# A change to a kernel

A Trainium2 kernel in raw Bass. Each change is traced through the code before it is run; then its result is given, and at the end why.

## The inputs

From the reference program:

~~~python
D_MODEL = 1024
BATCH = 1
SEQ = 256
DEPTH = 2
PLE_DIM = 256
D_FF = 2816
EPS = 1e-6
ROPE_THETA = 10000.0
RET_THETA = 10000.0
N_NORMS = 7
A_HEADS = 4
A_DK = 128
A_DV = 128
A_CHUNK = 64
B_Q_HEADS = 8
B_KV_HEADS = 2
B_HEAD_DIM = 64
B_WINDOW = 128
B_BLOCK = 128
C_HEADS = 4
C_DK = 256
C_DV = 512
C_CHUNK = 128
N_EVEN = (DEPTH + 1) // 2
N_ODD = DEPTH // 2
A_KW = A_HEADS * A_DK
A_VW = A_HEADS * A_DV
B_QW = B_Q_HEADS * B_HEAD_DIM
B_KW = B_KV_HEADS * B_HEAD_DIM
EVEN_SPLITS = [A_KW, 2 * A_KW, 2 * A_KW + A_VW, 2 * A_KW + 2 * A_VW, 2 * A_KW + 2 * A_VW + B_QW,
               2 * A_KW + 2 * A_VW + B_QW + B_KW]
EVEN_IN = 2 * A_KW + 2 * A_VW + B_QW + 2 * B_KW
EVEN_OUT = A_VW + B_QW
C_KW = C_HEADS * C_DK
C_VW = C_HEADS * C_DV
ODD_SPLITS = [C_KW, 2 * C_KW, 2 * C_KW + C_VW]
ODD_IN = 2 * C_KW + 2 * C_VW
ODD_OUT = C_VW
GRID_W = 64
CTX_LEN = 256
N_MIXERS = 3
POOL_WINDOWS = (2, 4, 8, 16)
POOL_GROUPS = 4
POOL_GW = D_MODEL // POOL_GROUPS
HEAD_DIM = 128
def setup_inputs(seed=0):
    out = dict(first_inputs(seed))
    for name, value in second_inputs(seed + 1).items():
        if name != "x":
            out[name + "_2"] = value
    return out
def setup_inputs(seed=0):
    import zlib
    import numpy as np
    out = dict(_drawn_inputs(seed))
    spreads = {}
    factors = {'hgrn_lb': 5.278,
     'ctx_2': 8.0,
     'ada_b_2': 2.848,
     'norm_g_2': 8.0,
     'pool_scale_2': 8.0,
     'attn_q_g_2': 8.0,
     'attn_k_g_2': 8.0,
     'final_g_2': 2.838}
    for name, (base, spread) in spreads.items():
        noise = np.random.default_rng([zlib.crc32(name.encode()), seed]).standard_normal(out[name].shape)
        drawn = base * np.exp(spread * noise) if base else spread * noise
        out[name] = __import__('jax').numpy.asarray(drawn.astype(out[name].dtype))
    for name, factor in factors.items():
        out[name] = (out[name] * factor).astype(out[name].dtype)
    return out
~~~

## The kernel

This version passes the check below. Parts that the changes do not touch are left out, as marked.

~~~python
from contextlib import ExitStack
import numpy as np
import concourse.bass as bass
from concourse import mybir
F32 = mybir.dt.float32
F32R = mybir.dt.float32r
I32 = mybir.dt.int32
ACT = mybir.ActivationFunctionType
ALU = mybir.AluOpType
AX_X = mybir.AxisListType.X
P = 128
D = 1024
KT = D // P
SEQ = 256
MT = SEQ // P
SLAB = 2048
NSLOT = 3
EPS = 1e-6
D_FF = 2816
FFN_STEPS = D_FF // 256
MLP_H = 4096
MLP_STEPS = MLP_H // 512
# ... lines 23 to 65 left out
class Ring:
# ... lines 67 to 71 left out
    def take(self):
        self.next += 1
        return self.back(1)
# ... lines 75 to 80 left out
def build(nc, T, out):
    with ExitStack() as ctx:
        def sb(name, shape, dt=F32):
            return ctx.enter_context(nc.sbuf_tensor(name, shape, dt))
        sems = {}
        def S(name):
            if name not in sems:
                sems[name] = ctx.enter_context(nc.semaphore(name))
            return sems[name]
# ... lines 90 to 92 left out
        h_lat = sb("h_lat", [P, MT, D])
        h_ctx = sb("h_ctx", [P, MT, D])
        xt_hi = sb("xt_hi", [P, KT, SEQ], F32R)
        xt_lo = sb("xt_lo", [P, KT, SEQ], F32R)
        ht_hi = sb("ht_hi", [P, 4, SEQ], F32R)
        ht_lo = sb("ht_lo", [P, 4, SEQ], F32R)
# ... lines 99 to 102 left out
        tmp = sb("tmp", [P, 2048])
        gain = sb("gain", [P, D])
# ... lines 105 to 110 left out
        mod = sb("mod", [P, 2, 2, 2, KT])
        rope_cos = sb("rope_cos", [P, MT, 160])
        rope_sin = sb("rope_sin", [P, MT, 160])
        ssq = sb("ssq", [P, 4, MT])
        rstd = sb("rstd", [P, 4, MT])
# ... lines 116 to 122 stand in the diff
        ident = const[:, C_IDENT:C_TRI]
        def acc(m):
            return ps[:, 2 * m:2 * m + 2, :].rearrange("p b n -> p (b n)")
        def bank(b):
            return ps[:, b, :]
        def region(a, *shape):
            n = int(np.prod(shape))
            names = "abcde"[:len(shape)]
            spec = f"p ({' '.join(names)}) -> p {' '.join(names)}"
            return arena[:, a:a + n].rearrange(spec, **dict(zip(names, shape)))
        def cut(ap, *shape):
            names = "abcde"[:len(shape)]
            spec = f"p ({' '.join(names)}) -> p {' '.join(names)}"
            return ap.rearrange(spec, **dict(zip(names, shape)))
# ... lines 137 to 163 left out
        junk = arena[:, 14336:15360]
# ... lines 165 to 209 left out
        xn_c = region(5632, MT, D)
        xn_l = region(10240, MT, D)
        PAD = 8
        A = region(8192, 2, SEQ + 2 * PAD)
        B = region(8736, 2, SEQ + 2 * PAD)
        C = region(9280, 2, SEQ + 2 * PAD)
# ... lines 216 to 221 stand in the diff
        kT_a = region(2048, 2, 4, SEQ)
        qT_a = cut(tmp[:], 8, SEQ)
        rope_tab = (region(4096, 4, MT, 64), region(9728, 4, MT, 64))
        rope_t = region(5632, 2, 256)
        YCK = region(7680, MT, 512)
# ... lines 227 to 231 left out
        final_g = table[:]
# ... lines 233 to 245 left out
        def _(sp):
            sp.dma_start(const[:, 0:C_TRI], T["const_tab"][:, 0:C_TRI]).then_inc(S("ident_in"), 16)
            sp.dma_start(h_lat[:, 0], T["x"][0, 0:P]).then_inc(S("x_in0"), 16)
            def first_tables():
                sp.dma_start(h_lat[:, 1], T["x"][0, P:2 * P]).then_inc(S("x_in1"), 16)
# ... lines 251 to 253 left out
            ring = Ring()
# ... lines 255 to 308 left out
            def mlp(l):
                w1, w2 = T["mlp_w1_2"][l], T["mlp_w2_2"][l]
                def step(i):
                    load(block4(w1, 0, (i + 1) * 512))
                    load(block4(w1, 1, (i + 1) * 512))
                    load(wide(w2, 4 * i))
                    load(wide(w2, 4 * i + 2))
                load(block4(w1, 0, 0))
                load(block4(w1, 1, 0))
                ring.loop(sp, MLP_STEPS - 1, 4, step)
                load(wide(w2, 4 * MLP_STEPS - 4))
                load(wide(w2, 4 * MLP_STEPS - 2))
            ffn(0, 0)
            sp.dma_start(h_ctx[:], T["ctx_2"][0].rearrange("(m p) d -> p m d", p=P)).then_inc(S("ctx_in"), 16)
# ... lines 323 to 333 left out
                    load(block4(T["attn_w_qkv_2"][0], half, 512 * c))
            for j in range(4):
# ... lines 336 to 344 stand in the diff
            n = {k: 0 for k in ("x", "x2", "epi", "pj", "xn", "mlp")}
            def three(dst, a_hi, a_lo, slot, c0, width, start, stop):
                hi, lo = w_hi[:, slot, c0:c0 + width], w_lo[:, slot, c0:c0 + width]
                pe.matmul(dst, a_hi, hi, start=start, stop=False)
                pe.matmul(dst, a_hi, lo, start=False, stop=False)
                return pe.matmul(dst, a_lo, hi, start=False, stop=stop)
            def slab(slot, uses, half):
                pe.wait_ge(S(f"lo{slot}"), 2 * uses - 1 + half)
# ... lines 353 to 355 left out
            def x_fill(m, b0=6):
                for b in range(2):
                    if n["epi"]:
                        pe.wait_ge(S("h_upd"), 4 * n["epi"] - 3 + 2 * m + b)
# ... lines 360 to 368 left out
            def up_first(out0, sig0):
                f = n["x"]
                slots = (ring.take(), ring.take())
# ... lines 372 to 385 left out
            def up(out0, sig0):
# ... lines 387 to 399 left out
            def add_rows(a_hi, a_lo, k0, first, final, out0=0, sig0="acc0"):
                slot, uses = ring.take()
                for k in range(2):
                    slab(slot, uses, k)
                    for m in range(MT):
# ... lines 405 to 408 left out
                        if final and k == 1 and m == 0:
                            last.then_inc(S(sig0), 1)
                    last.then_inc(S(f"used{slot}"), 1)
            def tile_rows(m, slot, a_hi, a_lo, k0, k, first=False, final=False, b0=None):
                for h in range(2):
                    last = three(bank((2 * m if b0 is None else b0) + h), a_hi[:, k0 + k, m * P:(m + 1) * P],
                                 a_lo[:, k0 + k, m * P:(m + 1) * P], slot, k * 1024 + h * 512, 512, first, final)
                if m:
                    last.then_inc(S(f"used{slot}"), 1)
                return last
            def last_rows(k0, a_hi=xt_hi, a_lo=xt_lo, fill=True):
                slots = (ring.take(), ring.take())
                for m in range(MT):
                    for k in range(4):
                        slot, uses = slots[k // 2]
                        if m == 0:
                            slab(slot, uses, k % 2)
                        elif k == 3 and fill:
                            x_fill(0)
                        last = tile_rows(m, slot, a_hi, a_lo, k0 + k // 2 * 2, k % 2, final=k == 3)
# ... lines 429 to 434 stand in the diff
            def hidden(tag, j, tiles):
                pe.wait_ge(S(tag + "h1"), 2 * j + 2)
                for b in range(tiles // 2):
                    for k in range(2):
                        for m in range(MT):
                            c = (2 * b + k) * P
                            last = turn(ps[:, 6 + b, k * SEQ + m * P:k * SEQ + (m + 1) * P], h1[:, m, c:c + P])
                    last.then_inc(S(tag + "ht_ps"), 1)
# ... lines 443 to 468 left out
            def gate_row(l, part, v, halves, b0):
                pe.wait_ge(S("mod_set"), l + 1)
                for half in halves:
                    for k in range(4):
                        g = ada_of(l, part, v)[:, 4 * half + k:4 * half + k + 1].to_broadcast([P, P])
                        last = pe.matmul(ps[:, b0 + half, k * P:(k + 1) * P], g, ident, start=True, stop=True)
                    last.then_inc(S("gate_ps"), 1)
# ... lines 476 to 499 left out
            def ctx_job_read(i):
                if i == 0:
                    pe.wait_ge(S("gate_set"), 2)
# ... lines 503 to 506 left out
            def xn_fill(m, src, b0=6):
                for b in range(2):
                    if n["x2"]:
                        pe.wait_ge(S("x2_t"), 2 * n["x2"] - 1 + b)
                    for k in range(4):
                        c = (4 * b + k) * P
# ... lines 513 to 527 stand in the diff
                                     slot, k % 4 * 512, 512, k == 0, k == KT - 1)
                        if m and k % 2:
                            last.then_inc(S(f"used{slot}"), 1)
                    if m == 0:
                        last.then_inc(S(sig0), 1)
            def ffn(run, out0=4):
                base = FFN_STEPS * run
                ada = ADA_STEPS * run
                if out0 == 0:
                    pe.wait_ge(S("acc_free"), 4 * n["epi"] - 2)
# ... lines 538 to 541 left out
                if run == 3:
                    gate_row(0, 2, 1, (0,), 6)
                    pe.wait_ge(S("gate_set"), 1)
                def ht(i):
                    return ht_hi[:, 2 * (i % 2):2 * (i % 2) + 2], ht_lo[:, 2 * (i % 2):2 * (i % 2) + 2]
                for i in range(FFN_STEPS - 1):
# ... lines 548 to 550 left out
                    pe.wait_ge(S("f_ht"), base + i + 1)
# ... lines 552 to 569 left out
                pe.wait_ge(S("f_ht"), base + j + 1)
# ... lines 571 to 573 left out
                last.then_inc(S("acc0"), 1)
# ... lines 575 to 580 left out
                tile_rows(1, slot2, *ht(j), 0, 1, final=True)
            pe.wait_ge(S("ident_in"), 16)
            pe.wait_ge(S("vec_in"), 96)
            vec_rows = tmp[:, 0:384].rearrange("p (j n) -> p j n", j=3)
# ... lines 585 to 591 stand in the diff
            def even_chunk(c, width, jobs):
                if c >= 2:
                    pe.wait_ge(S("e_pa"), (1, 2, 3)[c - 2] if c < 5 else 3)
                    pe.wait_ge(S("e_pd"), (1, 2, 2, 3)[c - 2])
                out0 = 4 + 2 * (c % 2)
                per = 2048 // width
                if width == 512:
                    slots = (ring.take(), ring.take())
                else:
                    slots = (ring.take(),)
# ... lines 602 to 899 left out
            add_rows(xt_hi, xt_lo, 6, False, False)
            pe.wait_ge(S("y_lo"), 8)
# ... lines 902 to 910 stand in the diff
                        for b in range(2):
# ... lines 912 to 922 left out
                            if k == KT - 1 and b == 0:
                                last.then_inc(S("m_up0"), 1)
                        last.then_inc(S(f"used{slot}"), 1)
# ... lines 926 to 934 stand in the diff
                    job(i)
                    pe.wait_ge(S("m_ht"), 2 * (base + i) + 1)
                    add_rows(ht_hi, ht_lo, 0, i == 0, False)
                    pe.wait_ge(S("m_ht"), 2 * (base + i) + 2)
# ... lines 939 to 946 stand in the diff
                add_rows(ht_hi, ht_lo, 0, False, False)
                job(MLP_STEPS)
                pe.wait_ge(S("m_ht"), 2 * (base + MLP_STEPS))
                add_rows(ht_hi, ht_lo, 2, False, True)
# ... lines 951 to 957 stand in the diff
                elif i < 3:
# ... lines 959 to 972 left out
            def lat_job_read(i):
                if i == 0:
                    pe.wait_ge(S("gate_set"), 4)
                elif i < 3:
                    pe.wait_ge(S("p_t"), 4 + 2 * i)
                elif i < 5:
                    pe.wait_ge(S("p_free"), 2 * i)
                elif i == 5:
# ... lines 981 to 987 stand in the diff
                elif i == 1:
                    gate_row(1, 2, 0, (0, 1), 6)
                elif i == 7:
# ... lines 991 to 994 left out
            def gate_job_read(i):
                if i < 2:
                    pe.wait_ge(S("gate_set"), 8 + 2 * i)
# ... lines 998 to 1045 left out
            pe.wait_ge(S("x2_lo"), 2 * n["x2"])
            up(4, "pj0")
            def lat_fill():
                wait_xn()
# ... lines 1050 to 1058 stand in the diff
            up(6, "pj0")
            pe.wait_ge(S("a_rope"), 1)
# ... lines 1061 to 1065 left out
            turn_heads(YQ[0], 0)
            chunk_free(5)
# ... lines 1068 to 1074 stand in the diff
            pe.wait_ge(S("a_rope"), 3)
            turn_heads(YQ[1], 4)
# ... lines 1077 to 1110 left out
            out_slots.append(ring.take())
            out_rows(0, 3).then_inc(S("acc0"), 1)
            n["epi"] += 1
            out_rows(1, 2)
# ... lines 1115 to 1132 stand in the diff
            n = {k: 0 for k in ("x", "x2", "sq", "epi", "pj", "gate", "pool", "mlp")}
            def split_half(slot, uses, half):
# ... lines 1135 to 1138 left out
                act.activation(w_hi[:, slot, c], raw[:, slot, c], ACT.Copy).then_inc(S(f"hi{slot}"), 1)
            def split(halves=(0, 1)):
                slot, uses = ring.back(1) if halves == (1,) else ring.take()
                for half in halves:
                    split_half(slot, uses, half)
            def squares_of(m, src, scale=1.0):
                if n["sq"] or m:
                    act.wait_ge(S("ssq"), 2 * n["sq"] + m)
                act.activation(junk, src, ACT.Square, scale=scale,
                               accum_out=ssq[:, n["sq"] % 4, m:m + 1]).then_inc(S("ssq"), 1)
                n["sq"] += m
# ... lines 1150 to 1152 left out
            def x_high(m, i0, i1, scale):
                t = slice(m * P, (m + 1) * P)
                base = 16 * n["x"] + 8 * m
                for i in range(i0, i1):
# ... lines 1157 to 1159 left out
                    else:
                        act.wait_ge(S("x_lo"), base + i - 1)
# ... lines 1162 to 1164 left out
            def x_high_as_is(m, b, b0=6):
                act.wait_ge(S("x_ps"), 4 * n["x"] + 2 * m + b + 1)
                act.activation(xt_hi[:, 4 * b:4 * b + 4, m * P:(m + 1) * P], cut(bank(b0 + b), 4, P),
                               ACT.Copy).then_inc(S("x_hi"), 4)
# ... lines 1169 to 1188 left out
            def gate_copy(dst, half, b):
                act.wait_ge(S("gate_ps"), n["gate"] + 1)
                n["gate"] += 1
                act.activation(dst[:, half * 512:(half + 1) * 512], bank(b), ACT.Copy).then_inc(S("gate_set"), 1)
            def xn_tile0(h, xn):
# ... lines 1194 to 1202 stand in the diff
                if n["pool"]:
                    act.wait_ge(S("pooled"), n["pool"])
# ... lines 1205 to 1212 left out
            def x2_turn(scale, bias, b0=6):
# ... lines 1214 to 1217 left out
                if i >= 2:
                    act.wait_ge(S("x2_lo"), i - 1)
# ... lines 1220 to 1227 left out
            def acc_when_done(m):
                if m == 0:
                    act.wait_ge(S("acc0"), n["epi"] + 1)
# ... lines 1231 to 1239 left out
            def ffn(run, out0=4):
                base = FFN_STEPS * run
# ... lines 1242 to 1254 left out
                def turned(i):
                    act.wait_ge(S("f_ht_ps"), base + i + 1)
                    act.activation(ht_hi[:, 2 * (i % 2):2 * (i % 2) + 2, :], cut(bank(6), 2, SEQ),
                                   ACT.Copy).then_inc(S("f_ht_hi"), 1)
# ... lines 1259 to 1333 left out
            def evict(c, m, func=ACT.Copy, scale=None):
                chunk_done(c, m)
                col, width = EVEN_CHUNKS[c]
                return act.activation(Ye[:, m, col:col + width], ps[:, 4 + 2 * (c % 2) + m, 0:width], func,
                                      scale=rstd[:, k, m:m + 1] if scale is None else scale)
            def exps(buf, i0, i1, blk):
                for i in range(i0, i1):
                    c = blk * 8 + i
                    last = act.activation(buf[:, i, :], buf[:, i, :], ACT.Exp, bias=nm[:, c:c + 1],
                                          accum_out=sm[:, c:c + 1])
# ... lines 1344 to 1392 left out
            def o_squares(m):
                act.wait_ge(S("e_o"), m + 3)
                for h in range(4):
                    i = 4 * m + h
                    last = act.activation(o_junk[:, i, :], ps[:, 4 + m, h * P:(h + 1) * P], ACT.Square,
                                          accum_out=ssq_h[:, i:i + 1])
# ... lines 1399 to 1413 left out
            def ple(l):
# ... lines 1415 to 1426 left out
                if l:
                    mods = (scale_of(0, 1, 1), ada_of(0, 3, 1))
# ... lines 1429 to 1456 left out
            def o_squares(h):
                for m in range(MT):
# ... lines 1459 to 1462 left out
                    act.activation(cut(tmp[:], 4, 512)[:, i % 4], bank(2 * (h % 2) + m), ACT.Square,
                                   accum_out=ssq_h[:, 8 + i:9 + i]).then_inc(S("o_ssq"), 1)
# ... lines 1465 to 1498 left out
            def mlp(job, b0=4, last=False):
                base = MLP_STEPS * n["mlp"]
                n["mlp"] += 1
                def turned(j):
                    for half in range(2):
                        if j == base:
                            act.wait_ge(S("m_ht_ps"), 2 * j // MLP_STEPS + half + 1)
                        else:
                            act.wait_ge(S("m_h1"), 2 * j + half + 1)
                            wait_used(4 - half)
                        act.activation(ht_hi[:, 2 * half:2 * half + 2, :],
                                       cut(bank(6 + half) if j == base else h1[:, half, :], 2, SEQ),
                                       ACT.Copy).then_inc(S("m_ht_hi"), 1)
                def relu(j, k_back, b0=4):
                    for m in range(MT):
                        if m == 0:
                            act.wait_ge(S("m_up0"), j + 1)
                        else:
# ... lines 1517 to 1526 stand in the diff
                    relu(base + i + 1, 3)
                    job(i)
# ... lines 1529 to 1531 left out
                if not last:
                    job(MLP_STEPS - 1)
                    split()
                    split()
# ... lines 1536 to 1543 stand in the diff
                elif i < 3 and i > 0:
                    pool_in(0, 2 * i - 2, 6)
                    pool_in(0, 2 * i - 1, 7)
                elif i == 5:
# ... lines 1548 to 1550 left out
                    norm(h_lat, "h_upd", 4 * 9, xn_l)
                elif i == 7:
                    for _ in range(4):
                        x2_turn(scale_of(0, 1, 0), ada_of(0, 3, 0))
# ... lines 1555 to 1562 stand in the diff
                elif i == 1:
                    act.wait_ge(S("acc_free"), 4 * 9)
                    gate_copy(table, 0, 6)
                    gate_copy(table, 1, 7)
                elif i == 7:
# ... lines 1568 to 1574 stand in the diff
                for m in range(MT):
                    for h in range(4):
                        i = cols + 4 * m + h
                        last = act.activation(junk[:, (4 * m + h) * P:(4 * m + h) * P + P], y[:, m, h * P:(h + 1) * P], ACT.Square,
                                              accum_out=ssq_h[:, i:i + 1])
                last.then_inc(S("a_sq"), 1)
            def evict(c, to):
                act.wait_ge(S("pj0"), n["pj"] + c + 1)
                act.activation(to, bank(4 + 2 * (c % 2)), ACT.Copy).then_inc(S("pj_act"), 1)
# ... lines 1584 to 1588 left out
            def exps(b, js):
                for j in js:
                    c = 4 * b + j
                    act.wait_ge(S("a_mx"), b + 1)
                    act.activation(E[b % 2][:, j, :], bank(4 * (b % 2) + j), ACT.Exp, bias=anm[:, c:c + 1],
                                   scale=qsc[:, c:c + 1], accum_out=asm[:, c:c + 1]).then_inc(S("a_e"), 1)
            def turned_weights(b):
                for j in (0, 2):
                    act.wait_ge(S("a_pT"), 4 * b + j + 1)
                    act.activation(PT_a[b % 2][:, j], cut(bank(4 * (b % 2) + j), 4, P),
                                   ACT.Copy).then_inc(S("a_PTa"), 1)
            mods = (scale_of(1, 0, 0), ada_of(1, 0, 0))
            split()
            split()
            norm(h_lat, "h_upd", 4 * 10, xn_l)
            evict(0, YCK[:, 0])
            split()
# ... lines 1606 to 1617 stand in the diff
            head_squares(YK, 2, 24)
            act.wait_ge(S("qk_g_in"), 48)
# ... lines 1620 to 1650 left out
            split()
            mods = (scale_of(1, 1, 0), ada_of(1, 3, 0))
# ... lines 1653 to 1672 stand in the diff
            n = {k: 0 for k in ("x", "x2", "sq", "epi", "pj", "ple", "step", "pool", "y", "mlp")}
            TT = dve.tensor_tensor
            def step(ins):
                n["step"] += 1
                ins.then_inc(S("dve_step"), 1)
                dve.wait_ge(S("dve_step"), n["step"])
# ... lines 1679 to 1683 left out
            def split(halves=(0, 1)):
                slot, uses = ring.back(1) if halves == (1,) else ring.take()
                for half in halves:
                    split_half(slot, uses, half)
# ... lines 1688 to 1709 left out
                tile_product(m, half, acc(m), "acc_free")
# ... lines 1711 to 1722 left out
                tile_update(0, "acc_free", done)
# ... lines 1724 to 1730 left out
                tile_update(1, "acc_free", done)
# ... lines 1732 to 1738 left out
                tile_update(0, "acc_free", done)
# ... lines 1740 to 1745 left out
                tile_update(1, "acc_free", done)
# ... lines 1747 to 1812 left out
            def ffn(run, out0=4):
                base = FFN_STEPS * run
# ... lines 1815 to 1823 left out
                def ht_low(i):
                    dve.wait_ge(S("f_ht_hi"), base + i + 1)
                    half = slice(2 * (i % 2), 2 * (i % 2) + 2)
                    TT(ht_lo[:, half, :], cut(bank(6), 2, SEQ), ht_hi[:, half, :].bitcast(F32),
                       ALU.subtract).then_inc(S("f_ht"), 1)
                gated(base, out0)
                split()
                for i in range(FFN_STEPS - 1):
# ... lines 1832 to 1834 left out
                    gated(base + i + 1)
                    if run == 0 and i == 5:
                        top = tmp[:, 0:512]
# ... lines 1838 to 1844 stand in the diff
                        step(TT(lb, lb_in[:, 0], top, ALU.mult))
                        step(dve.tensor_scalar(homlb, lb, -0.5, 0.5, ALU.mult, ALU.add))
# ... lines 1847 to 1862 left out
                if run == 3:
                    xn_tile1(h_ctx, xn_c)
                ada_cols(run)
                if run % 2:
# ... lines 1867 to 1873 stand in the diff
            dve.wait_ge(S("silu_c"), 1)
            dve.wait_ge(S("s_zero"), 1)
# ... lines 1876 to 1896 left out
            def evict(c, m):
                if m == 0:
                    dve.wait_ge(S("e_p0"), c + 1)
                else:
                    slot, uses = slabs[EVEN_LAST[c]]
                    dve.wait_ge(S(f"used{slot}"), 2 * uses)
                col, width = EVEN_CHUNKS[c]
                return dve.tensor_scalar(Ye[:, m, col:col + width], ps[:, 4 + 2 * (c % 2) + m, 0:width],
                                         rstd[:, k, m:m + 1], None, ALU.mult)
            def rope(c, h0, count):
# ... lines 1907 to 1910 left out
                x1, x2 = x[:, :, :, 0, :], x[:, :, :, 1, :]
# ... lines 1912 to 2079 left out
            def rope_odd(c):
# ... lines 2081 to 2083 left out
                x1, x2 = x[:, :, :, 0, :], x[:, :, :, 1, :]
# ... lines 2085 to 2151 left out
            def gated_products(m, gate):
                for half in range(2):
                    c = slice(512 * half, 512 * half + 512)
                    TT(cut(tmp[:], 2, MT, 512)[:, half, m], acc(m)[:, c], gate[:, c], ALU.mult).then_inc(S("acc_free"), 1)
            def gated_sums(m, h, upd):
                for half in range(2):
                    c = slice(512 * half, 512 * half + 512)
                    dve.wait_ge(S("acc_free"), 4 * n["epi"] + 2 * m + half + 1)
                    TT(h[:, m, c], h[:, m, c], cut(tmp[:], 2, MT, 512)[:, half, m], ALU.add).then_inc(S(upd), 1)
            def gated_add(m, h, gate, gates, upd, k_back):
                dve.wait_ge(S("gate_set"), gates)
                if m == 0:
                    dve.wait_ge(S("acc0"), n["epi"] + 1)
                else:
                    slot, uses = ring.back(k_back)
                    dve.wait_ge(S(f"used{slot}"), 2 * uses)
                gated_products(m, gate)
                gated_sums(m, h, upd)
                n["epi"] += m
            def mlp(job, b0=4, last=False):
                base = MLP_STEPS * n["mlp"]
                n["mlp"] += 1
                def squared_relu(j, b0=4):
                    for m in range(MT):
                        dve.wait_ge(S("m_relu"), 2 * j + m + 1)
                        if j > base:
                            dve.wait_ge(S("m_ht"), 2 * j + m - 1)
                        TT(h1[:, m, :], bank(b0 + m), relu_s[:, m, :], ALU.mult).then_inc(S("m_h1"), 1)
                def ht_low(j):
                    for half in range(2):
                        dve.wait_ge(S("m_ht_hi"), 2 * j + half + 1)
                        TT(ht_lo[:, 2 * half:2 * half + 2, :],
# ... lines 2184 to 2193 stand in the diff
                    squared_relu(base + i + 1)
                    job(i)
                    split()
                    split()
                ht_low(base + MLP_STEPS - 1)
                if not last:
                    job(MLP_STEPS - 1)
# ... lines 2201 to 2207 stand in the diff
                        pool_sums(xn_l, g)
                elif i in (3, 4):
                    dve.wait_ge(S("gate_set"), 4)
# ... lines 2211 to 2216 left out
                elif i == 7:
                    for _ in range(4):
                        x2_split()
            mlp(lat_job, b0=0)
# ... lines 2221 to 2232 stand in the diff
                slot, uses = ring.back(k_back)
                dve.wait_ge(S(f"used{slot}"), 2 * uses)
                dve.tensor_copy(to, bank(5 + 2 * (c % 2))).then_inc(S("pj_dve"), 1)
            def key_norm(y, cols, count):
                dve.wait_ge(S("rstd_h"), count)
                yh = y.rearrange("p m (h d) -> p (m h) d", d=P)
                return TT(yh, yh, rstd_h[:, cols].unsqueeze(2).to_broadcast([P, 8, P]), ALU.mult)
            def rope_heads(y, tab, c):
# ... lines 2241 to 2243 left out
                dve.wait_ge(S("a_sq"), c)
                for m in range(MT):
                    x = y[:, m].rearrange("p (h s x d) -> p h s x d", h=4, s=2, x=2)
                    x1, x2 = x[:, :, :, 0, :], x[:, :, :, 1, :]
# ... lines 2248 to 2259 left out
            def maxima(b):
# ... lines 2261 to 2263 left out
                dve.wait_ge(S("rstd_h"), 8 + b % 2)
# ... lines 2265 to 2279 left out
            split()
            split()
# ... lines 2282 to 2296 stand in the diff
            step(key_norm(YK, slice(24, 32), 7))
            rope_heads(YK, rope_tab[1], 2)
            split()
            evict(3, YQ[0][:, 1], 3)
# ... lines 2301 to 2323 left out
            normed_out(3)
            for b in range(2):
# ... lines 2326 to 2357 stand in the diff
            def step(ins):
                n["step"] += 1
                ins.then_inc(S("pool_step"), 1)
                pool.wait_ge(S("pool_step"), n["step"])
            def tile_scale(m, factor=1.0):
# ... lines 2363 to 2367 left out
                pool.tensor_tensor(r, r, minus_half[:, 0:1], ALU.pow).then_inc(S("rstd"), 1)
                n["sq"] += m
            def token_scale(factor=1.0):
                for m in range(MT):
                    tile_scale(m, factor)
            def head_scale(cols, width):
                step(pool.tensor_scalar(rstd_h[:, cols], ssq_h[:, cols], 1.0 / width, EPS, ALU.mult, ALU.add))
                pool.tensor_tensor(rstd_h[:, cols], rstd_h[:, cols], minus_half[:, cols],
                                   ALU.pow).then_inc(S("rstd_h"), 1)
            def load_gain(l, j):
                if n["epi"]:
                    pool.wait_ge(S("h_upd"), 4 * n["epi"])
                n["epi"] += 1
                pool.dma_start(gain[:], T["norm_g"][l, j].partition_broadcast(P)).then_inc(S("gain_in"), 16)
# ... lines 2382 to 2484 left out
            token_scale()
            for i, cols in enumerate((0, 24, 8, 16)):
                pool.wait_ge(S("a_sq"), i + 1)
                head_scale(slice(cols, cols + 8), 128)
# ... lines 2489 to 2495 stand in the diff
          "pool_w_2", "pool_scale_2", "attn_w_qkv_2", "attn_w_o_2", "attn_q_g_2", "attn_k_g_2", "final_g_2")
def kernel(**inputs):
# ... lines 2498 to 2509 left out
~~~

## The check

Each version is built for the chip and then run in the instruction-level simulator with its race detector on. The run must end, and the outputs must be finite and agree with the reference within bounds. A version can fail by a data race, a semaphore race, a deadlock, NaN or inf, wrong values, a read of memory that it has not written, or a refusal by the build. The simulator fills memory that was never written with NaN and refuses most reads of bytes that still belong to an earlier tile.

## Change 1, to the kernel above

~~~diff
--- before.py
+++ after.py
@@ -116,7 +116,6 @@
         ssq_h = sb("ssq_h", [P, 32])
         rstd_h = sb("rstd_h", [P, 32])
         minus_half = sb("minus_half", [P, 32])
-        zeros = sb("zeros", [P, 512], mybir.dt.bfloat16)
         pos_i = sb("pos_i", [P, MT], I32)
         small = sb("small", [P, 256])
         ps = ctx.enter_context(nc.psum_tensor("ps", [P, 8, 512], F32))
@@ -216,6 +215,7 @@
         t_x = region(12288, 2, 4, P)
         relu_s = region(13312, MT, 512)
         out_t = region(8192, MT, D)
+        f_t = region(5632, MT, D)
         VL = region(0, MT, 512)
         VC = region(1024, MT, 512)
         qk_g = cut(arena[:, 1024:1280], 2, P)
@@ -336,9 +336,11 @@
                 load(wide(T["attn_w_o_2"][0], 2 * j))
             mlp(1)
             for m in range(MT):
-                sp.wait_ge(S("out_ready"), m + 1)
-                sp.dma_start(out[0, m * P:(m + 1) * P], out_t[:, m]).then_inc(S("stored"), 16)
-            sp.wait_ge(S("stored"), 32)
+                for half, sig in ((0, "out_ready"), (1, "out_ready1")):
+                    c = slice(512 * half, 512 * half + 512)
+                    sp.wait_ge(S(sig), m + 1)
+                    sp.dma_start(out[0, m * P:(m + 1) * P, c], out_t[:, m, c]).then_inc(S("stored"), 16)
+            sp.wait_ge(S("stored"), 64)
         @block.tensor
         def _(pe):
             ring = Ring()
@@ -429,6 +431,20 @@
                     if m == 0:
                         last.then_inc(S("acc0"), 1)
                         n["epi"] += 1
+            def final_rows(split):
+                slots = (ring.take(), ring.take())
+                for k in range(4):
+                    pe.wait_ge(S("m_ht"), split - 1 + k // 2)
+                    slot, uses = slots[k // 2]
+                    slab(slot, uses, k % 2)
+                    last = tile_rows(0, slot, ht_hi, ht_lo, k // 2 * 2, k % 2, final=k == 3)
+                last.then_inc(S("acc0"), 1)
+                for h in range(2):
+                    for k in range(4):
+                        slot, uses = slots[k // 2]
+                        last = three(bank(2 + h), ht_hi[:, k, P:2 * P], ht_lo[:, k, P:2 * P], slot,
+                                     k % 2 * 1024 + h * 512, 512, False, k == 3)
+                    last.then_inc(S("acc0"), 1)
             def acc_is_free():
                 if n["epi"]:
                     pe.wait_ge(S("acc_free"), 4 * n["epi"])
@@ -513,15 +529,15 @@
                         last = turn(ps[:, b0 + b, k * P:(k + 1) * P], src[:, m, c:c + P])
                     last.then_inc(S("x2_ps"), 1)
                 n["x2"] += 1
-            def up_tiles(out0, sig0, f=None, at=(), do=None):
+            def up_tiles(out0, sig0, f=None, at={}):
                 slots = (ring.take(), ring.take())
                 for m in range(MT):
                     for k in range(KT):
                         slot, uses = slots[k // 4]
                         if m == 0 and k % 2 == 0:
                             slab(slot, uses, k // 2 % 2)
-                        if (m, k) == at:
-                            do()
+                        if (m, k) in at:
+                            at[m, k]()
                         if f is not None:
                             pe.wait_ge(S("x2_lo"), 2 * (f + m) + k // 4 + 1)
                         last = three(bank(out0 + m), xt_hi[:, k, m * P:(m + 1) * P], xt_lo[:, k, m * P:(m + 1) * P],
@@ -585,7 +601,6 @@
             for j, rows_j in enumerate((112, 96, 56)):
                 turn(ps[:, j, 0:rows_j], vec_rows[0:rows_j, j, :]).then_inc(S("vec_ps"), 1)
             pe.wait_ge(S("x_in0"), 16)
-            pe.wait_ge(S("zeros_set"), 1)
             pe.wait_ge(S("vec_set"), 3)
             x_fill(0)
             ffn(0)
@@ -902,9 +917,14 @@
             last_rows(0, ht_hi, ht_lo)
             ffn(3)
             ple(1)
-            def up_turned(j):
-                pe.wait_ge(S("m_h1"), 2 * j + 2)
+            def up_turned(j, between=None):
+                if between is None:
+                    pe.wait_ge(S("m_h1"), 2 * j + 2)
+                elif j:
+                    pe.wait_ge(S("m_h1"), 2 * j)
                 for half in range(2):
+                    if half and between is not None:
+                        between()
                     slot, uses = ring.take()
                     for quarter in range(2):
                         slab(slot, uses, quarter)
@@ -926,9 +946,8 @@
             def mlp(job, job_read, last=False):
                 base = MLP_STEPS * n["mlp"]
                 n["mlp"] += 1
-                hidden("m_", base, 4)
                 for i in range(MLP_STEPS - 1):
-                    up_turned(base + i)
+                    up_turned(base + i, (lambda: hidden("m_", base, 4)) if i == 0 else None)
                     if i == 0:
                         acc_is_free()
                         pe.wait_ge(S("m_ht"), 2 * base + 2)
@@ -939,8 +958,7 @@
                     add_rows(ht_hi, ht_lo, 2, False, False)
                     job_read(i)
                 if last:
-                    pe.wait_ge(S("m_ht"), 2 * (base + MLP_STEPS))
-                    last_rows(0, ht_hi, ht_lo, fill=False)
+                    final_rows(2 * (base + MLP_STEPS))
                     return
                 job(MLP_STEPS - 1)
                 pe.wait_ge(S("m_ht"), 2 * (base + MLP_STEPS) - 1)
@@ -951,7 +969,8 @@
                 n["epi"] += 1
             f = n["x2"] - 1
             pe.wait_ge(S("acc_free"), 4 * n["epi"] - 2)
-            up_tiles(0, "m_up0", f, (0, 2), lambda: xn_fill(1, xn_c))
+            up_tiles(0, "m_up0", f, {(0, 2): lambda: xn_fill(1, xn_c)})
+            pe.wait_ge(S("z_ready"), 4)
             def lat_job(i):
                 if i == 0:
                     gate_row(0, 2, 0, (0, 1), 6)
@@ -981,7 +1000,7 @@
                     pe.wait_ge(S("gate_set"), 6)
             mlp(lat_job, lat_job_read)
             pe.wait_ge(S("x2_lo"), 2 * n["x2"])
-            up(4, "m_up0")
+            up(6, "m_up0")
             def gate_job(i):
                 if i == 0:
                     gate_row(0, 5, 0, (0, 1), 6)
@@ -1050,9 +1069,9 @@
                 acc_is_free()
                 xn_fill(0, xn_l, b0=0)
             f = n["x2"]
-            up_tiles(6, "pj0", at=(1, 6), do=lat_fill)
+            up_tiles(6, "pj0", at={(1, 0): lat_fill, (1, 6): lambda: xn_fill(1, xn_l, b0=2)})
             chunk_free(2)
-            up_tiles(4, "pj0", f, (0, 2), lambda: xn_fill(1, xn_l, b0=2))
+            up_tiles(4, "pj0", f)
             pe.wait_ge(S("a_kc"), 1)
             turn_heads(YCK, 0)
             chunk_free(3)
@@ -1068,7 +1087,7 @@
             def first_scores():
                 pe.wait_ge(S("a_T"), 6)
                 scores(0)
-            up_tiles(6, "pj0", at=(1, 0), do=first_scores)
+            up_tiles(6, "pj0", at={(1, 0): first_scores})
             n["pj"] += 6
             pe.wait_ge(S("pj_act"), n["pj"] - 1)
             pe.wait_ge(S("pj_dve"), n["pj"] - 1)
@@ -1115,18 +1134,18 @@
             out_rows(1, 3)
             def last_fill():
                 pe.wait_ge(S("xm"), 2)
-                xn_fill(1, xn_l)
+                xn_fill(1, xn_l, b0=4)
+            def no_job(i):
+                return
             f = n["x2"]
             pe.wait_ge(S("xm"), 1)
-            xn_fill(0, xn_l)
-            up_tiles(4, "m_up0", f, (0, 6), last_fill)
-            def last_gate(i):
-                if i == 0:
-                    gate_row(1, 5, 0, (0, 1), 6)
-            def last_gate_read(i):
-                if i == 0:
-                    pe.wait_ge(S("gate_set"), 12)
-            mlp(last_gate, last_gate_read, last=True)
+            xn_fill(0, xn_l, b0=4)
+            gate_row(1, 5, 0, (0, 1), 6)
+            pe.wait_ge(S("acc_free"), 4 * n["epi"] - 2)
+            up_tiles(0, "m_up0", f, {(0, 4): last_fill})
+            pe.wait_ge(S("x2_lo"), 2 * n["x2"])
+            pe.wait_ge(S("gate_set"), 12)
+            mlp(no_job, no_job, last=True)
         @block.scalar
         def _(act):
             ring = Ring()
@@ -1194,9 +1213,11 @@
                 k = (n["sq"] - 1) % 4
                 act.wait_ge(S("rstd"), 2 * n["sq"])
                 act.activation(xn[:, 0, :], h[:, 0, :], ACT.Copy, scale=rstd[:, k, 0:1]).then_inc(S("xn_act"), 1)
-            def norm(h, upd, count, xn):
+            def squares_when(h, upd, count):
                 act.wait_ge(S(upd), count)
                 squares(lambda m: h[:, m, :])
+            def norm(h, upd, count, xn):
+                squares_when(h, upd, count)
                 xn_tile0(h, xn)
             def pool_in(v, g, b):
                 act.wait_ge(S("p_ps"), n["pool"] + 1)
@@ -1517,10 +1538,17 @@
                             wait_used(k_back)
                         act.activation(relu_s[:, m, :], bank(b0 + m), ACT.Relu).then_inc(S("m_relu"), 1)
                 split()
-                job(-1)
                 relu(base, 2, b0)
                 split()
-                for i in range(MLP_STEPS - 1):
+                job(-1)
+                split()
+                turned(base)
+                split()
+                relu(base + 1, 3)
+                job(0)
+                split()
+                split()
+                for i in range(1, MLP_STEPS - 1):
                     turned(base + i)
                     split()
                     split()
@@ -1536,8 +1564,9 @@
                 n["epi"] += 1
             def lat_job(i):
                 if i == -1:
-                    norm(h_lat, "h_upd", 4 * 8, xn_l)
+                    squares_when(h_lat, "h_upd", 4 * 8)
                 elif i == 0:
+                    xn_tile0(h_lat, xn_l)
                     act.wait_ge(S("z_used"), 8)
                     gate_copy(gain, 0, 6)
                     gate_copy(gain, 1, 7)
@@ -1555,8 +1584,9 @@
             mlp(lat_job, b0=0)
             def gate_job(i):
                 if i == -1:
-                    norm(h_ctx, "c_upd", 8, xn_c)
+                    squares_when(h_ctx, "c_upd", 8)
                 elif i == 0:
+                    xn_tile0(h_ctx, xn_c)
                     act.wait_ge(S("p_free"), 8)
                     gate_copy(gain, 0, 6)
                     gate_copy(gain, 1, 7)
@@ -1568,7 +1598,7 @@
                     act.wait_ge(S("mod_set"), 2)
                     for _ in range(4):
                         x2_turn(scale_of(1, 0, 1), ada_of(1, 0, 1))
-            mlp(gate_job)
+            mlp(gate_job, b0=6)
             def head_squares(y, c, cols):
                 act.wait_ge(S("pj_act"), n["pj"] + c + 1)
                 act.wait_ge(S("pj_dve"), n["pj"] + c + 1)
@@ -1606,12 +1636,12 @@
             head_squares(YCK, 0, 0)
             act.wait_ge(S("qk_tab"), 1)
             evict(1, VC[:, 0])
-            split()
             x2_turn(*mods, b0=0)
             x2_turn(*mods, b0=0)
             split()
             x2_turn(*mods, b0=2)
             x2_turn(*mods, b0=2)
+            split()
             evict(2, YK[:, 0])
             split()
             split()
@@ -1653,20 +1683,30 @@
             act.wait_ge(S("h_upd"), 4 * 10 + 2)
             squares_of(0, h_lat[:, 0, :])
             split()
+            x2_turn(*mods, b0=4)
+            x2_turn(*mods, b0=4)
             act.wait_ge(S("h_upd"), 4 * 11)
             squares_of(1, h_lat[:, 1, :])
             n["epi"] += 1
-            for _ in range(4):
-                x2_turn(*mods)
-            def last_gate(i):
-                if i == 0:
-                    act.wait_ge(S("acc_free"), 4 * 10)
-                    gate_copy(gain, 0, 6)
-                    gate_copy(gain, 1, 7)
-            mlp(last_gate, last=True)
+            act.wait_ge(S("acc_free"), 4 * 10)
+            gate_copy(gain, 0, 6)
+            gate_copy(gain, 1, 7)
+            x2_turn(*mods, b0=4)
+            x2_turn(*mods, b0=4)
+            def no_job(i):
+                return
+            mlp(no_job, b0=0, last=True)
             for m in range(MT):
-                act.wait_ge(S("h_upd"), 4 * 11 + 2 * m + 2)
-                squares_of(m, h_lat[:, m, :])
+                for half in range(2):
+                    i = 2 * m + half
+                    c = slice(512 * half, 512 * half + 512)
+                    act.wait_ge(S("h_upd"), 4 * 11 + i + 1)
+                    act.activation(junk[:, c], h_lat[:, m, c], ACT.Square, scale=1.0 / 32,
+                                   accum_out=ssq_h[:, i:i + 1]).then_inc(S("a_sq"), 1)
+            for m in range(MT):
+                act.wait_ge(S("rstd_h"), 9 + m + 1)
+                act.activation(out_t[:, m, 0:512], f_t[:, m, 0:512], ACT.Copy,
+                               scale=rstd_h[:, m:m + 1]).then_inc(S("out_ready"), 1)
         @block.vector
         def _(dve):
             ring = Ring()
@@ -1838,7 +1878,7 @@
                         dve.wait_ge(S("rows_in"), 64)
                         step(TT(top, lb_in[:, 0], lb_in[:, 1], ALU.max))
                         TT(lb_in, lb_in, over(top, 1, 2), ALU.subtract).then_inc(S("e_lb_in"), 1)
-                    if run == 0 and i == 9:
+                    if run == 0 and i == 8:
                         dve.wait_ge(S("e_lb_exp"), 1)
                         step(TT(top, lb_in[:, 0], lb_in[:, 1], ALU.add))
                         step(dve.reciprocal(top, top))
@@ -1867,7 +1907,6 @@
                     handover_to_ple()
                 else:
                     handover(gain_of(l, 2))
-            dve.memset(zeros[:], 0.0).then_inc(S("zeros_set"), 1)
             for j, (dst, w) in enumerate(((norm_t, 112), (adab_t, 96), (vec_t, 56))):
                 dve.wait_ge(S("vec_ps"), j + 1)
                 dve.tensor_copy(dst[:], ps[:, j, 0:w]).then_inc(S("vec_set"), 1)
@@ -2184,10 +2223,16 @@
                            cut(bank(6 + half) if j == base else h1[:, half, :], 2, SEQ),
                            ht_hi[:, 2 * half:2 * half + 2, :].bitcast(F32), ALU.subtract).then_inc(S("m_ht"), 1)
                 split()
-                job(-1)
                 squared_relu(base, b0)
                 split()
-                for i in range(MLP_STEPS - 1):
+                split()
+                ht_low(base)
+                split()
+                squared_relu(base + 1)
+                job(0)
+                split()
+                split()
+                for i in range(1, MLP_STEPS - 1):
                     ht_low(base + i)
                     split()
                     split()
@@ -2201,7 +2246,7 @@
                     split()
                     split()
             def lat_job(i):
-                if i == -1:
+                if i == 0:
                     xn_tile1(h_lat, xn_l)
                 elif i in (1, 2):
                     for g in (2 * i - 2, 2 * i - 1):
@@ -2221,12 +2266,12 @@
             for m in range(MT):
                 gated_add(m, h_ctx, table, 6, "c_upd", 3)
             def gate_job(i):
-                if i == -1:
+                if i == 0:
                     xn_tile1(h_ctx, xn_c)
                 elif i == 7:
                     for _ in range(4):
                         x2_split()
-            mlp(gate_job)
+            mlp(gate_job, b0=6)
             for m in range(MT):
                 gated_add(m, h_lat, gain, 8, "h_upd", 3)
             def evict(c, to, k_back):
@@ -2282,15 +2327,15 @@
             xn_tile1(h_lat, xn_l)
             evict(0, YCK[:, 1], 3)
             split()
-            key_norm(YCK, slice(0, 8), 6).then_inc(S("a_kc"), 1)
             split()
             x2_split()
             x2_split()
             dve.wait_ge(S("qk_tab"), 1)
-            evict(1, VC[:, 1], 3)
-            split()
+            evict(1, VC[:, 1], 2)
             x2_split()
             x2_split()
+            split()
+            key_norm(YCK, slice(0, 8), 6).then_inc(S("a_kc"), 1)
             split()
             evict(2, YK[:, 1], 3)
             split()
@@ -2326,32 +2371,39 @@
                 x_low_as_is(1, b, 6)
             split()
             split()
-            k = n["sq"] % 4
-            n["sq"] += 1
+            def scaled_tile(m):
+                dve.wait_ge(S("rstd"), 2 * n["sq"] + m + 1)
+                dve.tensor_scalar(xn_l[:, m, :], h_lat[:, m, :], rstd[:, n["sq"] % 4, m:m + 1], None,
+                                  ALU.mult).then_inc(S("xm"), 1)
             gated_add(0, h_lat, table, 10, "h_upd", 2)
+            scaled_tile(0)
             split((0,))
-            dve.wait_ge(S("rstd"), 2 * n["sq"] - 1)
-            dve.tensor_scalar(xn_l[:, 0, :], h_lat[:, 0, :], rstd[:, k, 0:1], None, ALU.mult).then_inc(S("xm"), 1)
-            split((1,))
             gated_add(1, h_lat, table, 10, "h_upd", 3)
             x2_split()
             x2_split()
-            dve.wait_ge(S("rstd"), 2 * n["sq"])
-            dve.tensor_scalar(xn_l[:, 1, :], h_lat[:, 1, :], rstd[:, k, 1:2], None, ALU.mult).then_inc(S("xm"), 1)
+            split((1,))
+            scaled_tile(1)
+            n["sq"] += 1
             x2_split()
             x2_split()
-            def last_gate(i):
+            def no_job(i):
                 return
-            mlp(last_gate, last=True)
-            k = n["sq"] % 4
-            n["sq"] += 1
+            mlp(no_job, b0=0, last=True)
+            dve.wait_ge(S("final_g_in"), 16)
+            dve.wait_ge(S("gate_set"), 12)
             for m in range(MT):
-                gated_add(m, h_lat, gain, 12, "h_upd", 1)
-            dve.wait_ge(S("final_g_in"), 16)
-            for m in range(MT):
-                dve.wait_ge(S("rstd"), 2 * n["sq"] - 1 + m)
-                dve.scalar_tensor_tensor(out_t[:, m], h_lat[:, m], rstd[:, k, m:m + 1], final_g, ALU.mult,
-                                         ALU.mult).then_inc(S("out_ready"), 1)
+                for half in range(2):
+                    c = slice(512 * half, 512 * half + 512)
+                    t = cut(tmp[:], 2, MT, 512)[:, half, m]
+                    dve.wait_ge(S("acc0"), n["epi"] + 1 + m * (half + 1))
+                    step(TT(t, bank(2 * m + half), gain[:, c], ALU.mult))
+                    TT(h_lat[:, m, c], h_lat[:, m, c], t, ALU.add).then_inc(S("h_upd"), 1)
+                    dve.wait_ge(S("h_upd"), 4 * 11 + 2 * m + half + 1)
+                    last = TT(f_t[:, m, c], h_lat[:, m, c], final_g[:, c], ALU.mult)
+                r = rstd_h[:, m:m + 1]
+                dve.wait_ge(S("rstd_h"), 9 + m + 1)
+                dve.tensor_scalar(out_t[:, m, 512:1024], f_t[:, m, 512:1024], r, None,
+                                  ALU.mult).then_inc(S("out_ready1"), 1)
         @block.gpsimd
         def _(pool):
             n = {k: 0 for k in ("sq", "epi", "step")}
@@ -2489,7 +2541,12 @@
             token_scale()
             pool.wait_ge(S("acc_free"), 4 * 11)
             pool.dma_start(final_g, T["final_g_2"].partition_broadcast(P)).then_inc(S("final_g_in"), 16)
-            token_scale()
+            for m in range(MT):
+                pool.wait_ge(S("a_sq"), 4 + 2 * m + 2)
+                r = rstd_h[:, m:m + 1]
+                step(pool.tensor_scalar(r, ssq_h[:, 2 * m:2 * m + 1], ssq_h[:, 2 * m + 1:2 * m + 2], EPS,
+                                        ALU.add, ALU.add))
+                pool.tensor_tensor(r, r, minus_half[:, 0:1], ALU.pow).then_inc(S("rstd_h"), 1)
 INPUTS = ("x", "p", "positions", "norm_g", "ffn1_w_in", "ffn1_w_out", "ffn2_w_in", "ffn2_w_out", "ple_w_proj",
           "ple_w_gate", "even_w_in", "even_w_out", "hgrn_lb", "hgrn_onorm_g", "attn_sinks", "odd_w_in", "odd_w_out",
           "ret_onorm_g", "c_2", "ctx_2", "c_ctx_2", "ada_w_2", "ada_b_2", "norm_g_2", "mlp_w1_2", "mlp_w2_2",
~~~

### Trace

1. Hunks in order. `zeros` is dropped from SBUF. `f_t = region(5632, MT, D)` is added. SP stores the output in four half rows on `out_ready`/`out_ready1` and waits for `stored` 64. PE gains `final_rows` (banks 0-3, three increments of `acc0`). `up_tiles` takes a dict `at`. The `zeros_set` wait goes. `up_turned` gains `between`. PE `mlp` moves `hidden` into the first `up_turned` and ends in `final_rows`. A `z_ready` wait is added. The gate `up` uses banks 6 and 7. The attention entry moves both latent fills into chunk 1. `first_scores` is wrapped in a dict. The last MLP uses bank 0 up, fills in bank 4, and `gate_row` before it. ACT splits `norm` in two, unrolls trip 0 of `mlp`, uses `b0=6` in gate, moves one `split`, and rewrites the tail with `a_sq`, `rstd_h`, `out_t`. DVE has the e_lb job at i == 8, the `zeros` memset removed, `mlp` unrolled, `xn_tile1` moved to job 0, a reordered attention entry with `evict(1, VC[:, 1], 2)`, `scaled_tile`, and a new tail. Pool has a new final scale.

2. `zeros`. The memset, its increment and its PE wait go together, so no printed wait is orphaned. Whether an unseen line uses the tensor is not shown.

3. Ring bookkeeping of the unrolled DVE `mlp`. Old: split, split, then per trip two, two. Up to the end of trip 0 that is 1+1+2+2 = 6. New: 1, 1, 1, 1, then 2 = 6. `relu(base + 1, 3)` on ACT stands after four takes in both forms, so `wait_used(3)` names the same slab. The whole call takes 1+1+28+2 = 32 slabs. PE uses 2 in the `up` before, 28 in seven trips and 2 at the end, also 32. DVE therefore enters and leaves with two slabs of lookahead, which agrees with `gated_add(m, h_lat, gain, 8, "h_upd", 3)`: back(3) is the last w2 slab, with two slabs of the next matrix behind it.

4. Gate MLP with `b0=6`. Does `hidden`, which writes banks 6 and 7, meet the readers of the up result there? `hidden` waits for `m_h1` at 2j+2, which DVE raises after `bank(b0 + m)` is read for both tiles, and each of those follows ACT's `m_relu`. The banks are free by then.

5. Attention entry, PE side. Each chunk takes two slabs (`load(block4(T["attn_w_qkv_2"][0], half, 512 * c))`). Name them c0a, c0b, c1a, c1b, c2a, c2b. Chunk 0 is `up(4, "pj0")`. Chunk 1 is `up_tiles(6, ...)` with `lat_fill` at (1,0) and the second fill at (1,6). Chunk 2 is `up_tiles(4, "pj0", f)`. With f captured before both fills, chunk 2 waits for `x2_lo` at 2(f+m)+k//4+1: 2f+1 and 2f+2 for m=0, 2f+3 and 2f+4 for m=1. DVE's four `x2_split` calls supply those four counts, two per tile.

6. Attention entry, DVE side. After `mlp(gate_job, b0=6)` the last takes are c0a, c0b (step 3). The two printed `split()` calls take c1a, c1b. `evict(0, YCK[:, 1], 3)` then has back(3) = c0b, the last slab of chunk 0, which is right. `take` returns `self.back(1)`, so back(1) is the newest slab.

7. Next come `split()` and `split()`, taking c2a and c2b. Their three-slot ring places reuse those of c0b and c1a, both released by PE in chunks 0 and 1. Two `x2_split` follow, fed by `lat_fill`, giving `x2_lo` 2f+2.

8. Which slab does `evict(1, VC[:, 1], 2)` wait for? The takes end in c1b, c2a, c2b: back(1) = c2b, back(2) = c2a, back(3) = c1b. The old line, at the same number of takes, had 3 and waited for chunk 1's last slab. The new line waits for `used` of c2a's slot at `2 * uses`, that is, until PE has finished with c2a. As a cross-check, `evict(2, YK[:, 1], 3)` stands two takes later and names c2b, so the spacing confirms c1b for chunk 1.

9. When does PE release c2a? In `up_tiles`, `if m and k % 2: last.then_inc(S(f"used{slot}"), 1)`, so at m=1, k=1 and k=3 only. Chunk 2 has f set, so the matmul at m=1, k=0 first waits for `x2_lo` at 2f+3. That count is raised by the third `x2_split`. In the new DVE order it stands directly after `evict(1, VC[:, 1], 2)`.

10. Can something else break this? `x2_lo` comes from the DVE splits alone in the printed pairing, and the DVE stream is in order, so a wait inside `evict` blocks the third `x2_split`. PE's stream is in order too and stands at chunk 2, m=1, k=0, with c2a's `used` two short. Chunk 1's release does not help: it raises c1a's and c1b's slots, while c2a has the slot of c0b, whose total falls short by two. DVE waits for PE and PE waits for DVE, on every schedule. This is a cycle.

11. ACT at the same place: its `x2_turn(*mods, b0=2)` calls only wait for the fills at chunk 1. ACT does not advance DVE. It does not resolve step 10.

12. Last MLP entry. The fill at (0,4) needs slab half 0 of the second w1 slab, done by `split((0,))`; `split((1,))` follows the first two `x2_split`, and PE's slab wait for its half comes at k=6. DVE needs the fill for tile 1 after it. No cycle here.

13. Tail. `acc0` targets are 12, 13, 14 against `final_rows`' three increments. `rstd_h` starts at 9 and `a_sq` at 4, so 10/11 and 6/8 agree. ACT's rewrite of `junk` for m=1 is ordered, because DVE updates tile 1 only after `rstd_h` 10, which follows `a_sq` 6.

14. Does anything order `last = TT(f_t[:, m, c], ...)` for half 1 before `dve.tensor_scalar(out_t[:, m, 512:1024], f_t[:, m, 512:1024], ...)`? `last` gets no increment. The `rstd_h` wait depends on `h_upd`, raised by the instruction before the `f_t` write. The Trainium skill's VectorE page says a same-engine read after write is not made safe by the drain. This is a data race, but at the very end of the kernel.

15. Weighing. The `f_t` read of step 14 is a race met only after the last MLP. The cycle of steps 8 to 10 comes earlier, at attention chunk 1 and 2, and holds on every schedule: PE never reaches the last MLP. The forecast is that the run stops in a deadlock, DVE on `used` of c2a and PE on `x2_lo`.

Verdict before the run: it deadlocks (chance of passing: 4 in 100).

### Result

The version deadlocked.

~~~text
DeadlockException: Deadlock detected!
simulate(): machine quiescent with 63 timeline(s) still parked — deadlock:
  core 0 I-10254: parked on SemWait { wait: SyncWait { sync_type: semaphore, id: 195, ant_name: Some("x2_lo"), wait_mode: sem_ge_imm, wait_value: Some(15), wait_reg: None }, receive_overhead_ns: 29 }
  core 0 I-10276: 
~~~

## Trying a fix

Steps 8 to 10 found this fault. With f = 6, the message's `x2_lo` at 15 is chunk 2's wait at m=1, k=0. The line for I-10276 is cut. Distance 3 again names chunk 1's last slab. The unordered `f_t` read of step 14, which this stop hides, is mended with it.

~~~diff
--- before.py
+++ after.py
@@ -2332,5 +2332,5 @@
             x2_split()
             dve.wait_ge(S("qk_tab"), 1)
-            evict(1, VC[:, 1], 2)
+            evict(1, VC[:, 1], 3)
             x2_split()
             x2_split()
@@ -2400,5 +2400,5 @@
                     TT(h_lat[:, m, c], h_lat[:, m, c], t, ALU.add).then_inc(S("h_upd"), 1)
                     dve.wait_ge(S("h_upd"), 4 * 11 + 2 * m + half + 1)
-                    last = TT(f_t[:, m, c], h_lat[:, m, c], final_g[:, c], ALU.mult)
+                    step(TT(f_t[:, m, c], h_lat[:, m, c], final_g[:, c], ALU.mult))
                 r = rstd_h[:, m:m + 1]
                 dve.wait_ge(S("rstd_h"), 9 + m + 1)
~~~

Chunk 1 releases c1b without needing the third `x2_split`, so DVE can raise `x2_lo` to 15. The same wait keeps the tile 1 splits behind chunk 1's last reads. `step` orders the half 1 `f_t` write before its read and keeps the `dve_step` count. The main risk is in the left-out body of `x2_turn`: if it writes `xt_hi` itself, the fill at (1, 6) lets it race with matmuls 6 and 7. Chance of passing: 72 in 100.

The patched version passed the check.

The pass confirms that distance 3 removes the cycle; the patched version was not run on a chip. Both latent fills stay in chunk 1. The `step` on the `f_t` write was not tested alone, so its need is not proven; it makes DVE wait for each half's write and gives up that overlap. "With f = 6" is inferred from the message, because the value is not printed in full. The feared race rests on the left-out body of `x2_turn`, a guess.

## Why change 1 failed

The rule comes from the code: each queue waits in its own order, so two waits that each need the other's later instruction never end. Before the change, distance 3 named chunk 1's last slab at the same number of takes, and its release needed none of the splits behind the wait. A chip would hang too, since the same waits could never be met; not run.

The trace in hindsight. The forecast was right. Steps 8 to 10 decided it, and the result supports them.

Step 1 says the entry "moves both latent fills into chunk 1". `lat_fill` was already there, at (1, 6), and only the second fill changed chunks. Step 11 says the turns "only wait for the fills at chunk 1". `x2_turn` also holds `act.wait_ge(S("x2_lo"), i - 1)`, and the definition of i is left out.

Steps 5 to 7 rest partly on left-out lines for the slab order, and step 10 for who raises `x2_lo`. The pass agrees with both. Step 14's unordered `f_t` read was never reached in the failing run. The patched version puts a `step` on each half's write.

To carry over. When takes or fills are reordered around a wait of the form `back(k)`, name the slab it selects, find the instruction that releases it, and check that nothing before that release waits for work standing behind the wait.
